# A change to a kernel

A Trainium2 kernel in raw Bass. Each change is traced through the code before it is run; then its result is given, and at the end why.

## The inputs

From the reference program:

~~~python
D_MODEL = 1024
BATCH = 1
SEQ = 512
DEPTH = 1
DEC_BATCH = 1
DEC_SEQ = 1024
PAST_LEN = 128
GRID_W = 64
D_CONV = 1024
CONV_K = 31
N_HEADS = 16
HEAD_DIM = 64
D_ATTN = N_HEADS * HEAD_DIM
WIN_ROWS_MAX = 8
WIN_COLS = 16
Q_COL_BLOCK = 16
K_COL_BAND = Q_COL_BLOCK + WIN_COLS
N_COL_BLOCKS = GRID_W // Q_COL_BLOCK
D_IN = 3 * D_CONV + 4 * D_ATTN + 2 * D_MODEL
RMS_EPS = 1e-6
LN_EPS = 1e-5
NEG_INF = -1e30
kernel_name = "gated_conformer_conv_neighbourhood_attn_encoder"
_drawn_inputs = setup_inputs
def setup_inputs(seed: int = 0) -> dict:
    key = jax.random.key(seed)
    ks = jax.random.split(key, 16)
    f32 = jnp.float32
    nrm = lambda k, shape, s: jax.random.normal(k, shape, f32) * s
    return {
        "x_prompt": nrm(ks[0], (BATCH, SEQ, D_MODEL), 1.0),
        "x_sample": nrm(ks[1], (DEC_BATCH, DEC_SEQ, D_MODEL), 1.0),
        "norm_g": 1.0 + nrm(ks[2], (DEPTH, D_MODEL), 0.02),
        "w_in": nrm(ks[3], (DEPTH, D_MODEL, D_IN), D_MODEL ** -0.5),
        "b_gate": nrm(ks[4], (DEPTH, 2 * D_MODEL), 0.01),
        "dw_w": nrm(ks[5], (DEPTH, CONV_K, D_CONV), CONV_K ** -0.5),
        "dw_b": nrm(ks[6], (DEPTH, D_CONV), 0.02),
        "ln_g": 1.0 + nrm(ks[7], (DEPTH, D_CONV), 0.02),
        "ln_b": nrm(ks[8], (DEPTH, D_CONV), 0.02),
        "w_pw_a": nrm(ks[9], (DEPTH, D_CONV, D_MODEL), D_CONV ** -0.5),
        "rpb": nrm(ks[10], (DEPTH, N_HEADS, 2 * WIN_ROWS_MAX - 1, 2 * WIN_COLS - 1), 0.1),
        "w_o_b": nrm(ks[11], (DEPTH, D_ATTN, D_MODEL), D_ATTN ** -0.5),
        "w_out": nrm(ks[12], (DEPTH, D_MODEL, D_MODEL), D_MODEL ** -0.5),
        "final_g": 1.0 + nrm(ks[13], (D_MODEL,), 0.02),
    }
def setup_inputs(seed=0):
    import zlib
    import numpy as np
    out = dict(_drawn_inputs(seed))
    spreads = {}
    factors = {'norm_g': 8.0,
     'b_gate': 42.54,
     'dw_b': 24.411,
     'ln_g': 39.284,
     'ln_b': 40.232,
     'rpb': 8.0,
     'final_g': 7.548}
    for name, (base, spread) in spreads.items():
        noise = np.random.default_rng([zlib.crc32(name.encode()), seed]).standard_normal(out[name].shape)
        drawn = base * np.exp(spread * noise) if base else spread * noise
        out[name] = __import__('jax').numpy.asarray(drawn.astype(out[name].dtype))
    for name, factor in factors.items():
        out[name] = (out[name] * factor).astype(out[name].dtype)
    return out
~~~

## The kernel

This version passes the check below. Parts that the changes do not touch are left out, as marked.

~~~python
import functools
from contextlib import ExitStack
import numpy as np
import concourse.bass as bass
from concourse import mybir
from concourse.alu_op_type import AluOpType as ALU
F32 = mybir.dt.float32
F32R = mybir.dt.float32r
BF16 = mybir.dt.bfloat16
ACT = mybir.ActivationFunctionType
P = 128
D = 1024
KT = D // P
PROMPT, SAMPLE = 512, 1024
TOK = PROMPT + SAMPLE
CH = 512
NCH = TOK // CH
NT = TOK // P
GRID = 64
HEADS, HD = 16, 64
PAIRS = HEADS // 2
TAPS = 31
PAD = TAPS // 2
ULEN = PAD + PROMPT + PAD + SAMPLE + PAD
CLEN = ULEN - 2 * PAD
QB = 16
BAND = 32
BAND_START = [0, 8, 24, 32]
JKIND = [0, 1, 1, 2]
SEG_ROWS = [8, 12, 12]
SEG_KEY0 = [0, 512, 512 + 4 * GRID]
SEG_RG = [0, 2, 3]
SEG_E0 = [4, 4, 0]
BLK = 24
BLOCKS = 12
MEAN_SLOT = 30
VAR_STEP = 9
X_SLOT = 4
KINDS = 9
KIND_OFF = [0, 256, 512, 768, 1152, 1536, 1920, 2304, 2688]
MASKLEN = 3072
RROWS, RCOLS = 23, 64
EROWS, ECOLS = 16, 48
NPAR = TAPS + 5
I_DWB, I_LNG, I_LNB, I_BGA, I_BGB = range(TAPS, NPAR)
C_A, C_GLU, C_ZA, C_Q, C_K, C_V, C_ZB, C_GA, C_GB = (KT * n for n in range(9))
G_PRO = 2 * NT
G_UNIT = G_PRO + 4 * NCH
G_UNIT1 = G_UNIT + 6 * NCH
G_YB = G_UNIT1 + 24 * (PAIRS - 2) + 6 * NCH
G_YA = G_YB + 24
G_OUT = G_YA + 24
S_PRO = 8
S_UNIT = S_PRO + 4
S_UNIT1 = S_UNIT + 6
S_YB = S_UNIT1 + 8 * (PAIRS - 2) + 6
S_YA = S_YB + 8
S_OUT = S_YA + 8
S_END = S_OUT + 8
T_ZB, T_ZA, T_GA, T_GB, T_A, T_GLU, T_Q, T_K, T_GA2, T_GB2 = range(10)
FIRST_UNIT = (T_ZB, T_ZA, T_A, T_GLU, T_Q, T_K)
UNIT = (T_ZB, T_ZA, T_GA, T_GB, T_A, T_GLU, T_Q, T_K)
LAST_UNIT = (T_ZB, T_ZA, T_GA, T_GB, T_GA2, T_GB2)
RMS_EPS, LN_EPS = 1e-6, 1e-5
BIG = 1e30
EARLY = 11
EARLY0 = 17
def wslot(s):
    if s < S_PRO + 1:
        return (0, 1, 2, 3, X_SLOT, 0, 1, 2, 3)[s]
    return s % 2 if s < S_YB else (s + 2) % 4
def spacing(i):
    return 2 if isinstance(i, int) else 3
def tiles_of(i):
    if isinstance(i, int):
        return FIRST_UNIT if i == 0 else LAST_UNIT
    return UNIT
def late_taps(i, slot):
    if isinstance(i, int) and i == 0:
        n, slot = TAPS - EARLY0, min(slot, 12)
        return range(EARLY0 + n * slot // 12, min(EARLY0 + n * (slot + 1) // 12, TAPS))
    n = TAPS - EARLY
    return range(EARLY + n * slot // BLK, EARLY + n * (slot + 1) // BLK)
def squares_at(step):
    n = step - 2
    return range(KT * n // (VAR_STEP - 2), KT * (n + 1) // (VAR_STEP - 2)) if 0 <= n < VAR_STEP - 2 else ()
def norms_at(step):
    n = step - VAR_STEP - 2
    return range(3 * n, 3 * n + 3) if 0 <= n < KT else ()
def h_tiles(j):
    return range(3 * j, min(3 * j + 3, KT))
def piece_done(s):
    return G_PRO + 3 * (s - S_PRO) + 3
def build(nc, x_prompt, x_sample, norm_g, w_in, b_gate, dw_w, dw_b, ln_g, ln_b, w_pw_a, rpb,
          w_o_b, w_out, final_g, masks, y_prompt, y_sample):
    with ExitStack() as ctx:
        def sb(name, shape, dt=F32):
            return ctx.enter_context(nc.sbuf_tensor(name, shape, dt))
        def sem(name):
            return ctx.enter_context(nc.semaphore(name))
        def scratch(name, shape):
            return nc.dram_tensor(name, shape, F32, kind="Internal").ap()
        xs = sb("xs", [P, KT, 2, TOK], F32R)
        ws = sb("ws", [P, 4, 2, D], F32R)
        raw = sb("raw", [P, 2, D])
        ident = sb("ident", [P, P])
        par = sb("par", [P, KT, NPAR])
        small = sb("small", [P, 37])
        qk = sb("qk", [P, 2, TOK], F32R)
        work = sb("work", [P, 17928])
        at = [0]
        def take(n):
            at[0] += n
            return work[:, at[0] - n:at[0]]
# ... lines 115 to 124 left out
        stage = take(3 * CH).rearrange("p (s n) -> p s n", s=3)
        cur = take(TAPS + 3)
        xt = work[:, 0:8 * D].rearrange("p (s d) -> p s d", s=8)
        junk = work[:, 8 * D:9 * D]
        ngb = work[:, 9 * D:10 * D]
        raw2 = work[:, 11520:11520 + 2 * D].rearrange("p (s d) -> p s d", s=2)
        msk32 = work[:, 11520:11520 + MASKLEN]
        prow = work[:, 14656:14656 + D]
        table = work[:, 0:RROWS * RCOLS]
        cs = work[:, 0:8 * TOK].rearrange("p (k t) -> p k t", k=8)
# ... lines 135 to 152 left out
        def wt(s, part):
            return spare[:, part, :] if wslot(s) == X_SLOT else ws[:, wslot(s), part, :]
        def raw_of(s):
            return raw2[:, s - 2, :] if s in (2, 3) else raw[:, s % 2, :]
        def home(k):
            return tb if k == KT - 1 else cs[:, k if k < KT - 2 else KT - 1, :]
# ... lines 159 to 161 left out
        var = small[:, 16:16 + NT]
        ones = par[:].rearrange("p k n -> p (k n)")[:, 0:P]
        mn = small[:, 24:28]
        rsum = small[:, 28:32]
# ... lines 166 to 169 left out
        pg = [ctx.enter_context(nc.psum_tensor(f"pg{i}", [P, CH], F32)) for i in range(2)]
        pS = [ctx.enter_context(nc.psum_tensor(f"pS{i}", [P, CH], F32)) for i in range(4)]
        pT = ctx.enter_context(nc.psum_tensor("pT", [P, CH], F32))
        pO = ctx.enter_context(nc.psum_tensor("pO", [P, CH], F32))
        pH = [pT, pO, pS[2], pS[3]]
        v_d = scratch("v_d", [TOK, D])
        tb_d = scratch("tb_d", [PAIRS, P, TOK])
# ... lines 177 to 182 left out
        x_in = [sem(f"x_in{t}") for t in range(8)]
        par_in, mask_in, tab_in = sem("par_in"), sem("mask_in"), sem("tab_in")
        const_ok, par_ps, par_ok = sem("const_ok"), sem("par_ps"), sem("par_ok")
        table0, rel_out = sem("table0"), sem("rel_out")
        mask_ok, pads_ok = sem("mask_ok"), sem("pads_ok")
        sq_ok, ms_ok, rstd_ok, xn_ok, ht_ps = (sem(n) for n in ("sq_ok", "ms_ok", "rstd_ok", "xn_ok", "ht_ps"))
        x_hi, x_lo = sem("x_hi"), sem("x_lo")
        w_ld = [sem(f"w_ld{i}") for i in range(2)]
        w_ld2 = [sem(f"w_ld2{i}") for i in range(2)]
        ng_in = sem("ng_in")
        w_hi, w_lo = sem("w_hi"), sem("w_lo")
        w_used = sem("w_used")
        g_done = sem("g_done")
# ... lines 196 to 218 left out
        def w_tile(w, col):
            return w.rearrange("(k p) c -> p k c", p=P)[:, :, bass.ds(col, P)]
        def w_rows(w, col, s):
            return w.rearrange("(k p) c -> p k c", p=P)[:, 2 * s:2 * s + 2, col:col + CH]
        w0 = w_in[0]
        def tok_rows(prompt, sample, t):
            if t < PROMPT // P:
                return prompt[0, t * P:(t + 1) * P, :]
            return sample[0, t * P - PROMPT:(t + 1) * P - PROMPT, :]
        def row_of(a, i):
            return a[bass.ds(i, 1)].rearrange("a p n -> (a p) n")
        def chunk(n):
            return slice(n * CH, (n + 1) * CH)
        def grp(i, gi):
            if isinstance(i, int):
                return grs((G_UNIT if i == 0 else G_UNIT1 + 24 * (i - 1)) + gi)
            g = G_UNIT1 - 24 + gi
            return g % 2, 24 * i + (g + 1), 12 * i + (g // 2 + 1)
        def s_of(i):
            return S_UNIT if isinstance(i, int) and i == 0 else S_UNIT1 - 8
        def grs(g):
            return g % 2, g + 1, g // 2 + 1
        def seg_of(b):
            return b // 4, b % 4
        def blk(i, b, h):
            return 24 * i + 2 * b + h + 1
        def keys_of(b):
            return SEG_ROWS[seg_of(b)[0]] * BAND
        def kind_of(b):
            s, j = seg_of(b)
            return 3 * s + JKIND[j]
        def buf(b, h):
            return 2 * (b % 2) + h
        def pair_at(i, slot):
            c, r = divmod(slot - 1, 2 * spacing(i))
            return c if r == 0 and 0 <= c <= BLOCKS // 2 else None
        def late_pair_at(i, slot):
            return pair_at(i, slot - 1) if slot >= 2 else None
        def transposed_at(i, slot, half):
            m = 4 * spacing(i)
            c, r = divmod(2 * slot + half - 2, m)
            t = r - (6 if spacing(i) == 3 else 4)
            if 0 <= t < 4 and 0 <= c < BLOCKS // 2:
                return 2 * c + t // 2, t % 2
            return None
        def after(eng, sm, count):
            if not isinstance(count, int) or count > 0:
                eng.wait_ge(sm, count)
        block = ctx.enter_context(nc.Block())
        @block.sync
        def _(sp):
            def piece(s, src, split):
                if split is not None:
                    sp.wait_ge(w_lo, split)
                dst = raw_of(s).rearrange("p (k c) -> p k c", k=src.shape[1])
                sp.dma_start(dst, src).then_inc((w_ld2 if s in (2, 3) else w_ld)[s % 2], 16)
            def piece_s(s, src):
                piece(s, src, s - 1 if s >= 6 else s - 3 if s >= 4 else None)
            def load_x(t):
                if t >= 8:
                    sp.wait_ge(ht_ps, 2 * (t - 8) + 2)
                sp.dma_start(xt[:, t % 8, :], tok_rows(x_prompt, x_sample, t)).then_inc(x_in[t % 8], 16)
            load_x(0)
            for s in range(4):
                piece_s(s, w_rows(w0, C_V * P, s))
                if s % 2:
                    load_x(1 + s // 2)
            for t in range(3, 8):
                load_x(t)
            for s in range(4, 6):
                piece_s(s, w_rows(w0, C_V * P + CH, s - 4))
            sp.wait_ge(w_lo, 4)
            sp.dma_start(msk32, masks).then_inc(mask_in, 16)
            for t in range(8, NT):
                load_x(t)
            for s in range(6, 8):
                piece_s(s, w_rows(w0, C_V * P + CH, s - 4))
            def load_rel(i, built, heads=(0, 1)):
                after(sp, bias_ok, built)
                for h in heads:
                    for r in range(8):
                        src = rel_d[bass.ds(2 * i + h, 1), :, 7 - r:7 - r + EROWS, :].rearrange("a c r k -> (a c) r k")
                        sp.dma_start(et[h][QB * r:QB * r + QB, :, :], src).then_inc(e_in[h], 16)
            def load_v(i, used):
                after(sp, pv_done, used)
                v4 = v_d.rearrange("(g r t) d -> r t g d", g=6, r=4)
                for j in range(4):
                    for r in range(4):
                        src = v4[r, BAND_START[j]:BAND_START[j] + BAND, :, bass.ds(i * P, P)]
                        sp.dma_start(vb[BAND * r:BAND * r + BAND, :, j, :], src).then_inc(v_in, 16)
            sp.wait_ge(x_lo, 3 * KT)
            sp.wait_ge(rel_out, 16 * QB)
            load_rel(0, 0, (0,))
            for s, c in ((8, C_A), (9, C_GLU), (10, C_Q), (11, C_K)):
                piece_s(s, w_tile(w0, c * P))
            for n in range(3):
                sp.wait_ge(st_out[n], 128)
            load_v(0, 0)
            sp.wait_ge(g_done, piece_done(S_PRO))
            load_rel(0, 0, (1,))
            for s, c in ((12, C_ZB), (13, C_ZA)):
                piece_s(s, w_tile(w0, c * P))
            def unit(i):
                col = {T_GA: C_GA - 1, T_GB: C_GB - 1, T_A: C_A + 1, T_GLU: C_GLU + 1, T_Q: C_Q + 1, T_K: C_K + 1,
                       T_GA2: C_GA, T_GB2: C_GB}
                tiles, last = tiles_of(i), isinstance(i, int) and i > 0
                ahead = [col[t] for t in tiles[2:]] + ([] if last else [C_ZB + 1, C_ZA + 1])
                for n, c in enumerate(ahead):
                    s = s_of(i) + n + 2
                    piece(s, w_tile(w0, i * P + c * P), 8 * i + (s - 1))
                    if n == len(ahead) - 3 and not last:
                        load_rel(i + 1, 18 * i + 18)
                    if n == len(ahead) - 2 and not last:
                        load_v(i + 1, BLOCKS * i + BLOCKS)
# ... lines 333 to 336 left out
            def piece_y(s):
                if s < S_OUT:
                    piece_s(s, w_tile(w_o_b[0] if s < S_YA else w_pw_a[0], (s - S_YB) % KT * P))
                else:
                    piece_s(s, w_rows(w_out[0], CH * ((s - S_OUT) // 4), (s - S_OUT) % 4))
            piece_y(S_YB)
            piece_y(S_YB + 1)
            sp.wait_ge(tb_out, 16 * (PAIRS - 1))
            sp.wait_ge(pv_done, BLOCKS * PAIRS)
            sp.wait_ge(tap_ok, TAPS * PAIRS)
            for k in range(7):
                sp.dma_start(home(k), tb_d[k]).then_inc(tbs_in, 16)
            piece_y(S_YB + 2)
            for n in range(3):
                sp.wait_ge(st_out[n], 128 + 48 * PAIRS)
            sp.wait_ge(tap_ok, TAPS * PAIRS)
            for e in range(2 * 24):
                ct, n = (e % 24) // NCH, e % NCH
# ... lines 355 to 366 left out
            piece_y(S_OUT + 3)
            sp.wait_ge(x_lo, 12 * KT)
            sp.dma_start(fg, final_g.rearrange("(a n) -> a n", a=1).to_broadcast([P, D])).then_inc(fg_in, 16)
            for e in range(2 * NT):
                c, t = e // NT, e % NT
# ... lines 372 to 382 left out
        def _(pool):
# ... lines 384 to 388 left out
            for t in range(NT):
                pool.wait_ge(ms_ok, t + 1)
                nc.gpsimd.tensor_tensor(rstd[:, t:t + 1], ssq[:, t:t + 1], half, ALU.pow).then_inc(rstd_ok, 1)
            pool.wait_ge(x_lo, 3 * KT)
            nc.gpsimd.memset(table[0:HEADS, :], 0.0).then_inc(table0, 1)
            pool.wait_ge(table0, 1)
# ... lines 395 to 400 left out
            def unit(i):
                for kd in range(KINDS):
                    for h in range(2):
# ... lines 404 to 410 left out
                        nc.gpsimd.tensor_tensor(
                            bt[:, 2 * (kd % 2) + h, 0:nk].rearrange("p (r c) -> p r c", c=BAND),
                            mask[:, KIND_OFF[kd]:KIND_OFF[kd] + nk].rearrange("p (r c) -> p r c", c=BAND),
                            e, ALU.subtract).then_inc(bias_ok, 1)
            unit(0)
            with pool.Fori(1, PAIRS) as i:
                unit(i)
            pool.wait_ge(c_out, 32 * PAIRS)
            for k in range(KT):
                pool.wait_ge(x_lo, 5 * KT + k + 1 if k < KT - 2 else 6 * KT)
                pool.dma_start(cs[:, k, :], c_d[k]).then_inc(c_in[k], 16)
            pool.wait_ge(var_ok, 1)
            nc.gpsimd.tensor_tensor(var, var, half.to_broadcast([P, NT]), ALU.pow).then_inc(rcol_ok, 1)
            def load_za(e):
                n, k = e // KT, e % KT
                pool.dma_start(tmp3[:, chunk(e % 3)], za_d[k, :, chunk(n)]).then_inc(za_in[e % 3], 16)
# ... lines 427 to 440 left out
            for t in range(NT):
                pool.wait_ge(fms, t + 1)
                nc.gpsimd.tensor_tensor(rsf[:, t % 2:t % 2 + 1], ssf[:, t % 2:t % 2 + 1], half,
                                        ALU.pow).then_inc(frs, 1)
        @block.scalar
        def _(act):
            def split_hi(s, loaded, free_sem, free):
                act.wait_ge((w_ld2 if s in (2, 3) else w_ld)[s % 2], loaded)
                if free_sem is not None:
                    act.wait_ge(free_sem, free)
                nc.scalar.activation(wt(s, 0), raw_of(s), ACT.Copy).then_inc(w_hi, 1)
            def split_s(s, free_sem=None, free=0):
                if 5 <= s < 8:
                    free_sem, free = w_used, s - 4
                elif s == 8:
                    free_sem, free = g_done, NT
                elif s == 9:
                    free_sem, free = w_used, 6
                elif s == 10:
                    free_sem, free = w_used, 5
                elif S_PRO + 2 < s < S_YB:
                    free_sem, free = g_done, piece_done(s - 2)
                elif S_YB <= s < S_YB + 2:
                    free_sem, free = qk_done, BLK * PAIRS
                elif S_YB + 2 <= s < S_OUT + 4:
                    free_sem, free = g_done, piece_done(s - 4)
                split_hi(s, 16 * (s // 2 + 1) if s < 2 else 16 if s < 4 else 16 * (s // 2), free_sem, free)
            for r, n, src in ((0, TAPS, dw_w[0]), (I_DWB, 1, dw_b[0:1, :]), (I_LNG, 1, ln_g[0:1, :]),
                              (I_LNB, 1, ln_b[0:1, :]), (I_BGA, 1, b_gate[0:1, 0:D]), (I_BGB, 1, b_gate[0:1, D:2 * D])):
                act.dma_start(prow[r:r + n, :], src).then_inc(par_in, 16)
            act.dma_start(ngb, norm_g[0:1, :].to_broadcast([P, D])).then_inc(ng_in, 16)
            def square(t):
                act.wait_ge(x_in[t % 8], 16 * (t // 8 + 1))
                if t:
                    act.wait_ge(sq_ok, t)
                nc.scalar.activation(junk, xt[:, t % 8, :], ACT.Square,
                                     accum_out=ssq[:, t:t + 1]).then_inc(sq_ok, 1)
            def h_hi(t):
                for hf in range(2):
                    act.wait_ge(ht_ps, 2 * t + hf + 1)
                    nc.scalar.activation(xs[:, 4 * hf:4 * hf + 4, 0, t * P:(t + 1) * P],
                                         pH[(2 * t + hf) % 4][:].rearrange("p (k n) -> p k n", k=4),
                                         ACT.Copy).then_inc(x_hi, 1)
            def take_v(g):
                b, done, out = grs(g)
                act.wait_ge(g_done, done)
                if g >= 3:
                    act.wait_ge(st_out[g % 3], 16 * (g // 3))
                nc.scalar.activation(stage[:, g % 3, :], pg[b][:], ACT.Copy, scale=0.5).then_inc(g_out[b], 1)
                act.wait_ge(g_out[b], out)
                t, c = g % NT, g // NT
                act.dma_start(v_d[t * P:(t + 1) * P, chunk(c)], stage[:, g % 3, :]).then_inc(st_out[g % 3], 16)
            square(0)
            split_s(0)
            split_s(1)
            square(1)
            h_hi(0)
            split_s(2)
            split_s(3)
            for t in range(NT):
                if t + 2 < NT:
                    square(t + 2)
                if t + 1 < NT:
                    h_hi(t + 1)
                    take_v(t)
                if t == 4:
                    split_s(4)
            for s in range(5, 8):
                split_s(s)
            take_v(NT - 1)
            for t in range(NT):
                take_v(NT + t)
                if t == 4:
                    split_s(8)
            split_s(9)
            def take_a(b, done, n):
                act.wait_ge(g_done, done)
                off = PAD + n * CH + (PAD if n else 0)
                nc.scalar.activation(u[:, off:off + CH], pg[b][:], ACT.Copy, scale=0.5).then_inc(g_out[b], 1)
            def take_q(b, done, n, before=None):
                act.wait_ge(g_done, done)
                if before is not None:
                    act.wait_ge(qk_done, before)
                nc.scalar.activation(q_hi[:, chunk(n)].rearrange("p (j r c) -> p j r c", j=4, c=QB),
                                     pg[b][:].rearrange("p (r j c) -> p j r c", j=4, c=QB),
                                     ACT.Copy).then_inc(qk_hi, 1)
            def take_k(b, done, n):
                act.wait_ge(g_done, done)
                nc.scalar.activation(k_hi[:, chunk(n)], pg[b][:], ACT.Copy,
                                     scale=-(HD ** -0.5)).then_inc(qk_hi, 1)
            act.wait_ge(pads_ok, 3)
# ... lines 532 to 546 left out
            def refill_hi(phase, n, src_of, scale):
                g_next = {1: G_YB, 2: G_YA, 3: G_OUT}[phase]
                act.wait_ge(g_done, g_next - NCH + n + 1)
                for k in range(KT):
                    if phase == 2:
                        act.wait_ge(ta_ok, KT * n + k + 1)
                    if phase == 3 and k == KT - 1:
                        b, _, out = grs(G_OUT - NCH + n)
                        act.wait_ge(g_out[b], out)
                    nc.scalar.activation(xs[:, k, 0, chunk(n)], src_of(k), ACT.Copy, scale=scale).then_inc(x_hi, 1)
            def refill_tb(n):
                if n == 0:
                    act.wait_ge(tbs_in, 16 * 7)
                    act.wait_ge(o_out, NCH * PAIRS)
                refill_hi(1, n, lambda k: home(k)[:, chunk(n)], 1.0)
            def unit(i):
# ... lines 563 to 565 left out
                def gate_bias(ct):
                    nc.scalar.activation(cur[:, TAPS + 1:TAPS + 3],
                                         par[:, bass.ds(ct, 1), I_BGA:I_BGA + 2].rearrange("p a n -> p (a n)"),
                                         ACT.Copy, scale=0.5).then_inc(curg_ok, 1)
                if not first:
                    gate_bias(i - 1)
                def evac(gi):
# ... lines 573 to 581 left out
                    if tile == T_A:
                        act.wait_ge(tap_ok, TAPS * i + TAPS)
                        take_a(b, done, n)
                        return
# ... lines 586 to 596 left out
                    else:
# ... lines 598 to 601 left out
                        if gi == 4 * NCH:
                            gate_bias(i)
                            act.wait_ge(curg_ok, i + 1)
                        g = TAPS + 1 + (order - 1) % 2
                        nc.scalar.activation(st, pg[b][:], ACT.Tanh, scale=0.5,
                                             bias=cur[:, g:g + 1]).then_inc(g_out[b], 1)
                def store(gi):
                    tile, n = tiles[gi // NCH], gi % NCH
                    dst, ct = {T_ZA: (za_d, i), T_GA: (ga_d, i - 1), T_GB: (gb_d, i - 1), T_GA2: (ga_d, i),
                               T_GB2: (gb_d, i)}[tile]
                    b, _, out = grp(i, gi)
                    act.wait_ge(g_out[b], out)
                    act.dma_start(row_of(dst, ct)[:, chunk(n)], stage[:, n, :]).then_inc(st_out[n], 16)
                def probs(b, h):
                    act.wait_ge(t_ok, blk(i, b, h))
                    x = buf(b, h)
                    t = tt[:, x, 0:keys_of(b)]
                    nc.scalar.activation(t, t, ACT.Exp, scale=-1.0, bias=mn[:, x:x + 1],
                                         accum_out=rsum[:, x:x + 1]).then_inc(p_exp, 1)
                def probs_t(b, h):
                    act.wait_ge(tr_done, blk(i, b, h))
                    after(act, pv_done, BLOCKS * i + max(b - 1, 0))
                    nk = keys_of(b)
                    nc.scalar.activation(pt[:, buf(b, h), 0:nk], pT[:, 0:nk], ACT.Copy).then_inc(pt_ok, 1)
                for slot in range(2 * NCH * len(tiles)):
                    gi, hf = slot // 2, slot % 2
# ... lines 628 to 646 left out
                    if slot == BLK + 1:
                        act.wait_ge(tap_ok, TAPS * i + TAPS)
                        act.dma_start(row_of(c_d, i)[:, 0:PROMPT], cv[:, 0:PROMPT]).then_inc(c_out, 16)
                        act.dma_start(row_of(c_d, i)[:, PROMPT:TOK], cv[:, PROMPT + PAD:CLEN]).then_inc(c_out, 16)
# ... lines 651 to 653 left out
                    if last and slot == MEAN_SLOT + 1:
                        for m in range(NCH):
                            act.wait_ge(sum_ps, m + 1)
                            act.wait_ge(c_out, 32 * PAIRS)
                            nc.scalar.activation(lnB[:, chunk(m)], pS[m % 2][:], ACT.Copy, scale=1.0 / D).then_inc(mu_ok, 1)
                    if last and pos == 5 and hf == 1 and n >= 1:
                        refill_tb(n - 1)
# ... lines 661 to 668 left out
            def layernorm(step):
# ... lines 670 to 677 left out
                if step == VAR_STEP:
                    act.wait_ge(sum_ps, NCH + 1)
                    nc.scalar.activation(var, pS[1][:, 0:NT], ACT.Copy, scale=1.0 / D, bias=LN_EPS).then_inc(var_ok, 1)
                if step == VAR_STEP + 1:
                    for n in range(NCH):
                        act.wait_ge(sum_ps, NCH + n + 2)
                        nc.scalar.activation(lnB[:, chunk(n)], pS[n % 2][:], ACT.Copy).then_inc(lnr_ok, 1)
                for e in norms_at(step):
                    n, k = e // KT, e % KT
# ... lines 687 to 691 left out
            def store_m(gi):
                b, _, out = grs(G_YB + gi)
                act.wait_ge(g_out[b], out)
                act.dma_start(m_d[gi // NCH, :, chunk(gi % NCH)], gated[:, gi % 2, :]).then_inc(m_out[gi % 2], 16)
# ... lines 696 to 714 left out
            for e in range(2 * NT):
                c, t = e // NT, e % NT
                b, _, out = grs(G_OUT + e)
                act.wait_ge(g_out[b], out)
                src = res[:, t, :] if c == 0 else yst[:, t % 2, CH:D]
                acc = ssq[:, t:t + 1] if c == 0 else rstd[:, t:t + 1]
                if e:
                    act.wait_ge(fsq, e)
                nc.scalar.activation(sqj, src, ACT.Square, accum_out=acc).then_inc(fsq, 1)
                if e == NT - 2:
                    for j in range(3):
# ... lines 726 to 733 left out
            act.dma_start(tok_rows(y_prompt, y_sample, NT - 1), yst[:, (NT - 1) % 2, :]).then_inc(
                y_out[(NT - 1) % 2], 16)
            for b in range(2):
                act.wait_ge(y_out[b], 16 * NT // 2)
        @block.vector
        def _(dve):
            def split_lo(s, hi):
                dve.wait_ge(w_hi, hi)
                nc.vector.tensor_tensor(wt(s, 1), raw_of(s), wt(s, 0).bitcast(F32), ALU.subtract).then_inc(w_lo, 1)
            def split_s(s):
                split_lo(s, s + 1)
            def refill_lo(phase, n, src_of, scale):
                for k in range(KT):
                    dve.wait_ge(x_hi, 24 * phase + KT * n + k + 1)
                    nc.vector.scalar_tensor_tensor(xs[:, k, 1, chunk(n)], src_of(k), scale,
                                                   xs[:, k, 0, chunk(n)].bitcast(F32), ALU.mult,
                                                   ALU.subtract).then_inc(x_lo, 1)
            def mean_square_x(t):
                dve.wait_ge(sq_ok, t + 1)
                nc.vector.tensor_scalar(ssq[:, t:t + 1], ssq[:, t:t + 1], 1.0 / D, RMS_EPS, ALU.mult,
                                        ALU.add).then_inc(ms_ok, 1)
            def normalise(t):
                if t == 0:
                    dve.wait_ge(ng_in, 16)
                dve.wait_ge(rstd_ok, t + 1)
                x = xt[:, t % 8, :]
                nc.vector.scalar_tensor_tensor(x, x, rstd[:, t:t + 1], ngb, ALU.mult, ALU.mult).then_inc(xn_ok, 1)
            def h_lo(t):
                for hf in range(2):
                    dve.wait_ge(x_hi, 2 * t + hf + 1)
                    nc.vector.tensor_tensor(xs[:, 4 * hf:4 * hf + 4, 1, t * P:(t + 1) * P],
                                            pH[(2 * t + hf) % 4][:].rearrange("p (k n) -> p k n", k=4),
                                            xs[:, 4 * hf:4 * hf + 4, 0, t * P:(t + 1) * P].bitcast(F32),
                                            ALU.subtract).then_inc(x_lo, 1)
            mean_square_x(0)
            split_s(0)
            normalise(0)
            split_s(1)
            mean_square_x(1)
            h_lo(0)
            split_s(2)
            normalise(1)
            split_s(3)
            for t in range(1, NT):
                if t + 1 < NT:
                    mean_square_x(t + 1)
                h_lo(t)
                if t + 1 < NT:
                    normalise(t + 1)
                if t == 5:
                    split_s(4)
                    dve.wait_ge(par_ps, 1)
                    nc.vector.tensor_copy(par[:].rearrange("p k n -> p (k n)"), pS[0][:, 0:KT * NPAR]).then_inc(par_ok, 1)
            dve.wait_ge(mask_in, 16)
            nc.vector.tensor_copy(mask, msk32).then_inc(mask_ok, 1)
            dve.wait_ge(mask_ok, 1)
            nc.vector.memset(u[:, 0:PAD], 0.0).then_inc(pads_ok, 1)
            nc.vector.memset(u[:, PAD + PROMPT:2 * PAD + PROMPT], 0.0).then_inc(pads_ok, 1)
            nc.vector.memset(u[:, ULEN - PAD:ULEN], 0.0).then_inc(pads_ok, 1)
            for s in range(5, 10):
                split_s(s)
            def load_taps(ct, before):
                after(dve, tap_ok, before)
                if isinstance(ct, int) and ct == 0:
                    dve.wait_ge(par_ok, 1)
                nc.vector.tensor_copy(cur[:, 0:TAPS + 1], par[:, bass.ds(ct, 1), 0:TAPS + 1].rearrange(
                    "p a n -> p (a n)")).then_inc(cur_ok, 1)
            def tap(i, k):
                if k == 0:
                    dve.wait_ge(u_ok, 3 * i + 3)
                    dve.wait_ge(cur_ok, i + 1)
                    after(dve, c_out, 32 * i)
                    nc.vector.tensor_scalar(cv[:, 0:CLEN], u[:, 0:CLEN], cur[:, 0:1], cur[:, TAPS:TAPS + 1],
                                            ALU.mult, ALU.add).then_inc(tap_ok, 1)
                else:
                    dve.wait_ge(tap_ok, TAPS * i + k)
                    nc.vector.scalar_tensor_tensor(cv[:, 0:CLEN], u[:, k:k + CLEN], cur[:, k:k + 1],
                                                   cv[:, 0:CLEN], ALU.mult, ALU.add).then_inc(tap_ok, 1)
            def add_conv(i):
                dve.wait_ge(tap_ok, TAPS * i + TAPS)
                if isinstance(i, int) and i == 0:
                    nc.vector.tensor_copy(csum[:, 0:CLEN], cv[:, 0:CLEN]).then_inc(csum_ok, 1)
                else:
                    dve.wait_ge(csum_ok, i)
                    nc.vector.tensor_tensor(csum[:, 0:CLEN], csum[:, 0:CLEN], cv[:, 0:CLEN], ALU.add).then_inc(csum_ok, 1)
            def norm_constants():
                nc.vector.tensor_copy(lnh.rearrange("p (n k) -> p k n", n=2),
                                      par[:, :, I_LNG:I_LNB + 1]).then_inc(lnh_ok, 1)
                dve.wait_ge(lnh_ok, 1)
                dve.wait_ge(curg_ok, PAIRS)
                nc.vector.memset(ones, 1.0).then_inc(ones_ok, 1)
            def glu(ga, out, n):
                dve.wait_ge(g_out[ga[0]], ga[2])
                dve.wait_ge(g_out[out[0]], out[2])
                off = PAD + n * CH + (PAD if n else 0)
                nc.vector.scalar_tensor_tensor(u[:, off:off + CH], stage[:, n, :], 1.0, u[:, off:off + CH], ALU.add,
                                               ALU.mult).then_inc(u_ok, 1)
            def take_q_lo(b, hi, n):
                dve.wait_ge(qk_hi, hi)
                nc.vector.tensor_tensor(q_lo[:, chunk(n)].rearrange("p (j r c) -> p j r c", j=4, c=QB),
                                        pg[b][:].rearrange("p (r j c) -> p j r c", j=4, c=QB),
                                        q_hi[:, chunk(n)].bitcast(F32).rearrange("p (j r c) -> p j r c", j=4, c=QB),
                                        ALU.subtract).then_inc(g_out[b], 1)
            def take_k_lo(b, hi, n):
                dve.wait_ge(qk_hi, hi)
                nc.vector.scalar_tensor_tensor(k_lo[:, chunk(n)], pg[b][:], -(HD ** -0.5),
                                               k_hi[:, chunk(n)].bitcast(F32), ALU.mult,
                                               ALU.subtract).then_inc(g_out[b], 1)
            load_taps(0, 0)
            split_s(10)
# ... lines 844 to 857 left out
            def unit(i):
# ... lines 859 to 861 left out
                def scores(b, h):
                    nk, x = keys_of(b), buf(b, h)
                    dve.wait_ge(qk_done, blk(i, b, h))
                    dve.wait_ge(bias_ok, 18 * i + (2 * kind_of(b) + h + 1))
                    after(dve, tr_done, 24 * i + max(blk(0, b - 2, h), 0))
                    dve.nop(nofuse=True)
                    nc.vector.tensor_tensor_reduce(
                        out=tt[:, x, 0:nk], in0=pS[x][:, 0:nk], in1=bt[:, 2 * (kind_of(b) % 2) + h, 0:nk], scale=1.0,
                        scalar=3e38, op0=ALU.add, op1=ALU.min, accum_out=mn[:, x:x + 1]).then_inc(t_ok, 1)
                def probs(b, h):
                    x = buf(b, h)
                    t = tt[:, x, 0:keys_of(b)]
                    dve.wait_ge(p_exp, blk(i, b, h))
                    nc.vector.reciprocal(rinv[:, x:x + 1], rsum[:, x:x + 1]).then_inc(inv_ok, 1)
                    dve.wait_ge(inv_ok, blk(i, b, h))
                    nc.vector.tensor_scalar(t, t, rinv[:, x:x + 1], None, ALU.mult).then_inc(p_ok, 1)
                def take_o(s):
                    dve.wait_ge(pv_done, BLOCKS * i + (4 * s + 4))
                    bz, _, oz = grp(i, s)
                    dve.wait_ge(g_out[bz], oz)
                    z = tb[:, chunk(s)].rearrange("p (r j c) -> p j r c", j=4, c=QB)
                    o = pO[:].rearrange("p (j r c) -> p j r c", j=4, c=QB)
                    nc.vector.tensor_tensor(z, o, z, ALU.mult).then_inc(o_out, 1)
# ... lines 885 to 902 left out
                for slot in range(slots):
# ... lines 904 to 932 left out
                    if not last and slot == BLK + 1:
                        load_taps(i + 1, TAPS * i + TAPS)
                    if not last and slot >= slots - EARLY:
                        tap(i + 1, slot - (slots - EARLY))
# ... lines 937 to 941 left out
            def refill_tb(n):
                refill_lo(1, n, lambda k: home(k)[:, chunk(n)], 1.0)
# ... lines 944 to 947 left out
            def layernorm(step):
                for k in squares_at(step):
                    if k == 0:
                        dve.wait_ge(mu_ok, 3)
                    dve.wait_ge(c_in[k], 16)
                    nc.vector.tensor_tensor(cs[:, k, :], cs[:, k, :], lnB, ALU.subtract).then_inc(dev, 1)
                    if k >= 2:
                        add_square(k - 1)
                if step == VAR_STEP:
                    add_square(KT - 1)
                if step == VAR_STEP + 1:
                    dve.wait_ge(rcol_ok, 1)
                    nc.vector.tensor_tensor(diag, ident[:].unsqueeze(1).to_broadcast([P, NT, P]),
                                            var.unsqueeze(2).to_broadcast([P, NT, P]), ALU.mult).then_inc(diag_ok, 1)
                for e in norms_at(step):
                    n, k = e // KT, e % KT
# ... lines 964 to 967 left out
            def add_square(k):
                dve.wait_ge(sq_a, k + 1)
                if k >= 2:
                    dve.wait_ge(sq_v, k - 1)
                nc.vector.tensor_tensor(lnA, lnA, tmp3, ALU.add).then_inc(sq_v, 1)
# ... lines 973 to 1006 left out
            def finish(t):
                dve.wait_ge(frs, t + 1)
                r = rsf[:, t % 2:t % 2 + 1]
                nc.vector.scalar_tensor_tensor(yst[:, t % 2, 0:CH], res[:, t, :], r, fg[:, 0:CH], ALU.mult,
                                               ALU.mult).then_inc(y_ok, 1)
                nc.vector.scalar_tensor_tensor(yst[:, t % 2, CH:D], yst[:, t % 2, CH:D], r, fg[:, CH:D], ALU.mult,
                                               ALU.mult).then_inc(y_ok, 1)
            def mean_square(t):
                dve.wait_ge(fsq, NT + t + 1)
                s = ssf[:, t % 2:t % 2 + 1]
                nc.vector.tensor_tensor(s, ssq[:, t:t + 1], rstd[:, t:t + 1], ALU.add).then_inc(fmid, 1)
                dve.wait_ge(fmid, t + 1)
                nc.vector.tensor_scalar(s, s, 1.0 / D, RMS_EPS, ALU.mult, ALU.add).then_inc(fms, 1)
# ... lines 1020 to 1041 left out
        def _(pe):
            PASSES = ((1, 0), (0, 1), (0, 0))
            def half_group(b, s, n, hf, ready=None, midway=None):
                for k in range(4 * hf, 4 * hf + 4):
                    if k % 4 == 2 and midway is not None:
                        midway()
                    if ready is not None:
                        pe.wait_ge(x_lo, ready + k + 1)
                    for wpart, xpart in PASSES:
                        last = nc.tensor.matmul(pg[b][:], wt(s, wpart)[:, k * P:(k + 1) * P],
                                                xs[:, k, xpart, chunk(n)], start=(k == 0 and wpart == 1),
                                                stop=(k == KT - 1 and (wpart, xpart) == (0, 0)))
                return last
            def token_group(g, s0, t, phase, first, midway=None):
                b = g % 2
                if g >= 2:
                    pe.wait_ge(g_out[b], g // 2)
                for k in range(KT):
                    if t == 0 and k % 2 == 0:
                        pe.wait_ge(w_lo, s0 + k // 2 + 1)
                    if k == 4 and midway is not None:
                        h_t(midway)
                    if first:
                        pe.wait_ge(x_lo, 2 * t + k // 4 + 1 if phase == 0 else 24 * phase + KT * (t // 4) + k + 1)
                    for xpart, wpart in PASSES:
                        last = nc.tensor.matmul(pg[b][:], xs[:, k, xpart, t * P:(t + 1) * P],
                                                wt(s0 + k // 2, wpart)[:, chunk(k % 2)], start=(k == 0 and xpart == 1),
                                                stop=(k == KT - 1 and (xpart, wpart) == (0, 0)))
                    if t == NT - 1 and k in (1, 3, 5):
                        last.then_inc(w_used, 1)
                last.then_inc(g_done, 1)
            def h_t(t):
                pe.wait_ge(xn_ok, t + 1)
                for hf in range(2):
                    if 2 * t + hf >= 4:
                        pe.wait_ge(x_lo, 2 * t + hf - 3)
                    for k in range(4):
                        last = nc.tensor.transpose(pH[(2 * t + hf) % 4][:, k * P:(k + 1) * P],
                                                   xt[:, t % 8, (4 * hf + k) * P:(4 * hf + k + 1) * P], ident[:])
                    last.then_inc(ht_ps, 1)
            def params():
                pe.wait_ge(par_in, 16 * 6)
                for k in range(KT):
                    last = nc.tensor.transpose(pS[0][:, k * NPAR:(k + 1) * NPAR], prow[0:NPAR, k * P:(k + 1) * P],
                                               ident[0:NPAR, 0:NPAR])
                last.then_inc(par_ps, 1)
            pe.wait_ge(const_ok, 3)
            h_t(0)
            for t in range(NT):
                token_group(t, 0, t, 0, True, t + 1 if t + 1 < NT else None)
                if t == 3:
                    params()
            for t in range(NT):
                token_group(NT + t, 4, t, 0, False)
            for m in range(4):
                for n in range(NCH):
                    g = G_PRO + NCH * m + n
                    if n == 0:
                        pe.wait_ge(w_lo, S_PRO + m + 1)
                    pe.wait_ge(g_out[g % 2], g // 2)
                    half_group(g % 2, S_PRO + m, n, 0)
                    half_group(g % 2, S_PRO + m, n, 1).then_inc(g_done, 1)
            def column_sums(part, taken):
                for n in range(NCH):
                    if n == 2:
                        pe.wait_ge(taken, 1)
                    nc.tensor.matmul(pS[n % 2][:], ones, part(n), start=True, stop=True).then_inc(sum_ps, 1)
            def unit(i):
                tiles = tiles_of(i)
                def scores(b):
                    s, j = seg_of(b)
                    nk = keys_of(b)
                    if b == 0:
                        for gi in (-2, -1):
                            bank, _, out = grp(i, gi)
                            pe.wait_ge(g_out[bank], out)
                    after(pe, t_ok, 24 * i + 4 * (b // 2))
                    for qpart, kpart in ((q_lo, k_hi), (q_hi, k_lo), (q_hi, k_hi)):
                        for h in range(2):
                            rows = slice(HD * h, HD * h + HD)
                            q = qpart[rows, s * CH + j * P:s * CH + (j + 1) * P]
                            k = kpart[rows, SEG_KEY0[s]:SEG_KEY0[s] + SEG_ROWS[s] * GRID].rearrange(
                                "p (r c) -> p r c", c=GRID)[:, :, BAND_START[j]:BAND_START[j] + BAND]
                            mm = nc.tensor.matmul(pS[buf(b, h)][:, 0:nk], q, k, start=qpart is q_lo, stop=kpart is k_hi and qpart is q_hi)
                            if kpart is k_hi and qpart is q_hi:
                                mm.then_inc(qk_done, 1)
                def transposes(b, h):
                    pe.wait_ge(p_ok, blk(i, b, h))
                    after(pe, pt_ok, blk(i, b, h) - 1)
                    for c in range(keys_of(b) // P):
                        mm = nc.tensor.transpose(pT[:, c * P:(c + 1) * P], tt[:, buf(b, h), c * P:(c + 1) * P], ident[:])
                    mm.then_inc(tr_done, 1)
# ... lines 1134 to 1147 left out
                for slot in range(2 * NCH * len(tiles)):
# ... lines 1149 to 1164 left out
                    if hf == 0:
                        if n == 0:
                            pe.wait_ge(w_lo, 8 * i + (s + 1))
                        pe.wait_ge(g_out[bank], out - 1)
                    if tiles is LAST_UNIT and slot == MEAN_SLOT:
# ... lines 1170 to 1179 left out
            for phase, g0, s0 in ((1, G_YB, S_YB), (2, G_YA, S_YA)):
                for gi in range(24):
                    tile, n = gi // NCH, gi % NCH
                    g, s = g0 + gi, s0 + tile
                    if phase == 1 and gi == VAR_STEP + 1:
                        pe.wait_ge(sq_v, KT - 1)
                        pe.wait_ge(mu_ok, 3)
                        for t in range(NT):
                            mm = nc.tensor.matmul(pS[1][:, t:t + 1], lnA[:, t * P:(t + 1) * P], ones[:, 0:1],
                                                  start=True, stop=True)
                        mm.then_inc(sum_ps, 1)
# ... lines 1191 to 1193 left out
                    if n == 0:
                        pe.wait_ge(w_lo, s + 1)
                    pe.wait_ge(g_out[g % 2], g // 2)
                    ready = 24 * phase + KT * n if tile == 0 else None
# ... lines 1198 to 1219 left out
INPUTS = ["x_prompt", "x_sample", "norm_g", "w_in", "b_gate", "dw_w", "dw_b", "ln_g", "ln_b", "w_pw_a", "rpb",
          "w_o_b", "w_out", "final_g"]
def kernel(**inputs):
# ... lines 1223 to 1226 left out
    for name in INPUTS + ["masks"]:
        a = window_masks() if name == "masks" else np.ascontiguousarray(inputs[name])
        arrays[f"in_{name}"] = a
        args.append(nc.dram_tensor(f"in_{name}", a.shape, mybir.dt.from_np(a.dtype), kind="ExternalInput").ap())
    for name, n in (("y_prompt", PROMPT), ("y_sample", SAMPLE)):
        args.append(nc.dram_tensor(name, (1, n, D), F32, kind="ExternalOutput").ap())
# ... lines 1233 to 1236 left out
~~~

## The check

Each version is built for the chip and then run in the instruction-level simulator with its race detector on. The run must end, and the outputs must be finite and agree with the reference within bounds. A version can fail by a data race, a semaphore race, a deadlock, NaN or inf, wrong values, a read of memory that it has not written, or a refusal by the build. The simulator fills memory that was never written with NaN and refuses most reads of bytes that still belong to an earlier tile.

## Change 1, to the kernel above

~~~diff
--- before.py
+++ after.py
@@ -279,18 +279,23 @@
                     sp.wait_ge(ht_ps, 2 * (t - 8) + 2)
                 sp.dma_start(xt[:, t % 8, :], tok_rows(x_prompt, x_sample, t)).then_inc(x_in[t % 8], 16)
             load_x(0)
-            for s in range(4):
+            sp.dma_start(ngb, norm_g[0:1, :].to_broadcast([P, D])).then_inc(ng_in, 16)
+            for s in range(2):
                 piece_s(s, w_rows(w0, C_V * P, s))
-                if s % 2:
-                    load_x(1 + s // 2)
-            for t in range(3, 8):
+            load_x(1)
+            for s in range(2, 4):
+                piece_s(s, w_rows(w0, C_V * P, s))
+            for t in range(2, 8):
                 load_x(t)
             for s in range(4, 6):
                 piece_s(s, w_rows(w0, C_V * P + CH, s - 4))
+            for t in range(8, NT):
+                load_x(t)
             sp.wait_ge(w_lo, 4)
             sp.dma_start(msk32, masks).then_inc(mask_in, 16)
-            for t in range(8, NT):
-                load_x(t)
+            for r, n, src in ((0, TAPS, dw_w[0]), (I_DWB, 1, dw_b[0:1, :]), (I_LNG, 1, ln_g[0:1, :]),
+                              (I_LNB, 1, ln_b[0:1, :]), (I_BGA, 1, b_gate[0:1, 0:D]), (I_BGB, 1, b_gate[0:1, D:2 * D])):
+                sp.dma_start(prow[r:r + n, :], src).then_inc(par_in, 16)
             for s in range(6, 8):
                 piece_s(s, w_rows(w0, C_V * P + CH, s - 4))
             def load_rel(i, built, heads=(0, 1)):
@@ -465,22 +470,17 @@
                 elif S_YB + 2 <= s < S_OUT + 4:
                     free_sem, free = g_done, piece_done(s - 4)
                 split_hi(s, 16 * (s // 2 + 1) if s < 2 else 16 if s < 4 else 16 * (s // 2), free_sem, free)
-            for r, n, src in ((0, TAPS, dw_w[0]), (I_DWB, 1, dw_b[0:1, :]), (I_LNG, 1, ln_g[0:1, :]),
-                              (I_LNB, 1, ln_b[0:1, :]), (I_BGA, 1, b_gate[0:1, 0:D]), (I_BGB, 1, b_gate[0:1, D:2 * D])):
-                act.dma_start(prow[r:r + n, :], src).then_inc(par_in, 16)
-            act.dma_start(ngb, norm_g[0:1, :].to_broadcast([P, D])).then_inc(ng_in, 16)
             def square(t):
                 act.wait_ge(x_in[t % 8], 16 * (t // 8 + 1))
                 if t:
                     act.wait_ge(sq_ok, t)
                 nc.scalar.activation(junk, xt[:, t % 8, :], ACT.Square,
                                      accum_out=ssq[:, t:t + 1]).then_inc(sq_ok, 1)
-            def h_hi(t):
-                for hf in range(2):
-                    act.wait_ge(ht_ps, 2 * t + hf + 1)
-                    nc.scalar.activation(xs[:, 4 * hf:4 * hf + 4, 0, t * P:(t + 1) * P],
-                                         pH[(2 * t + hf) % 4][:].rearrange("p (k n) -> p k n", k=4),
-                                         ACT.Copy).then_inc(x_hi, 1)
+            def h_hi(t, hf):
+                act.wait_ge(ht_ps, 2 * t + hf + 1)
+                nc.scalar.activation(xs[:, 4 * hf:4 * hf + 4, 0, t * P:(t + 1) * P],
+                                     pH[(2 * t + hf) % 4][:].rearrange("p (k n) -> p k n", k=4),
+                                     ACT.Copy).then_inc(x_hi, 1)
             def take_v(g):
                 b, done, out = grs(g)
                 act.wait_ge(g_done, done)
@@ -492,16 +492,18 @@
                 act.dma_start(v_d[t * P:(t + 1) * P, chunk(c)], stage[:, g % 3, :]).then_inc(st_out[g % 3], 16)
             square(0)
             split_s(0)
+            h_hi(0, 0)
             split_s(1)
+            h_hi(0, 1)
             square(1)
-            h_hi(0)
             split_s(2)
             split_s(3)
             for t in range(NT):
                 if t + 2 < NT:
                     square(t + 2)
                 if t + 1 < NT:
-                    h_hi(t + 1)
+                    for hf in range(2):
+                        h_hi(t + 1, hf)
                     take_v(t)
                 if t == 4:
                     split_s(4)
@@ -758,39 +760,42 @@
                 dve.wait_ge(rstd_ok, t + 1)
                 x = xt[:, t % 8, :]
                 nc.vector.scalar_tensor_tensor(x, x, rstd[:, t:t + 1], ngb, ALU.mult, ALU.mult).then_inc(xn_ok, 1)
-            def h_lo(t):
-                for hf in range(2):
-                    dve.wait_ge(x_hi, 2 * t + hf + 1)
-                    nc.vector.tensor_tensor(xs[:, 4 * hf:4 * hf + 4, 1, t * P:(t + 1) * P],
-                                            pH[(2 * t + hf) % 4][:].rearrange("p (k n) -> p k n", k=4),
-                                            xs[:, 4 * hf:4 * hf + 4, 0, t * P:(t + 1) * P].bitcast(F32),
-                                            ALU.subtract).then_inc(x_lo, 1)
+            def h_lo(t, hf):
+                dve.wait_ge(x_hi, 2 * t + hf + 1)
+                nc.vector.tensor_tensor(xs[:, 4 * hf:4 * hf + 4, 1, t * P:(t + 1) * P],
+                                        pH[(2 * t + hf) % 4][:].rearrange("p (k n) -> p k n", k=4),
+                                        xs[:, 4 * hf:4 * hf + 4, 0, t * P:(t + 1) * P].bitcast(F32),
+                                        ALU.subtract).then_inc(x_lo, 1)
             mean_square_x(0)
+            normalise(0)
             split_s(0)
-            normalise(0)
+            h_lo(0, 0)
             split_s(1)
+            h_lo(0, 1)
             mean_square_x(1)
-            h_lo(0)
+            normalise(1)
             split_s(2)
-            normalise(1)
             split_s(3)
             for t in range(1, NT):
                 if t + 1 < NT:
                     mean_square_x(t + 1)
-                h_lo(t)
+                for hf in range(2):
+                    h_lo(t, hf)
                 if t + 1 < NT:
                     normalise(t + 1)
                 if t == 5:
                     split_s(4)
-                    dve.wait_ge(par_ps, 1)
-                    nc.vector.tensor_copy(par[:].rearrange("p k n -> p (k n)"), pS[0][:, 0:KT * NPAR]).then_inc(par_ok, 1)
             dve.wait_ge(mask_in, 16)
             nc.vector.tensor_copy(mask, msk32).then_inc(mask_ok, 1)
             dve.wait_ge(mask_ok, 1)
             nc.vector.memset(u[:, 0:PAD], 0.0).then_inc(pads_ok, 1)
             nc.vector.memset(u[:, PAD + PROMPT:2 * PAD + PROMPT], 0.0).then_inc(pads_ok, 1)
             nc.vector.memset(u[:, ULEN - PAD:ULEN], 0.0).then_inc(pads_ok, 1)
-            for s in range(5, 10):
+            for s in range(5, 8):
+                split_s(s)
+            dve.wait_ge(par_ps, 1)
+            nc.vector.tensor_copy(par[:].rearrange("p k n -> p (k n)"), pS[0][:, 0:KT * NPAR]).then_inc(par_ok, 1)
+            for s in range(8, 10):
                 split_s(s)
             def load_taps(ct, before):
                 after(dve, tap_ok, before)
@@ -1089,8 +1094,7 @@
             h_t(0)
             for t in range(NT):
                 token_group(t, 0, t, 0, True, t + 1 if t + 1 < NT else None)
-                if t == 3:
-                    params()
+            params()
             for t in range(NT):
                 token_group(NT + t, 4, t, 0, False)
             for m in range(4):
~~~

### Trace

1. The hunks in order.
 - SP: the `ngb` load comes right after `load_x(0)`. The order becomes pieces 0, 1, x1, pieces 2, 3, x2..x7, pieces 4, 5, x8..x11, then `msk32`, then the six `prow` loads (`par_in`), then pieces 6, 7.
 - ACT: its seven DMA issues are gone. `h_hi` takes a half. The opening is square(0), split 0, h_hi(0,0), split 1, h_hi(0,1), square(1), split 2, split 3.
 - DVE: `h_lo` takes a half. The opening is mean_square_x(0), normalise(0), split 0, h_lo(0,0), split 1, h_lo(0,1), mean_square_x(1), normalise(1), split 2, split 3. The `par_ps` wait and the `par` copy move from t == 5 to between split 7 and split 8.
 - PE: `params()` moves from after group 3 to after group 11.

2. Does the opening form a cycle? DVE's mean_square_x(0) needs sq_ok 1, which ACT gives first. normalise(0) needs ng_in 16, issued second on SP with no wait, and rstd_ok 1 from Pool. It increments xn_ok to 1. PE's h_t(0) then needs only const_ok and xn_ok 1, and raises ht_ps to 1 and 2. ACT's split 0 needs w_ld[0] 16, and h_hi(0,0) needs ht_ps 1. DVE's split 0 needs w_hi 1, and h_lo(0,0) needs x_hi 1. Split 1 needs w_hi 2 and h_lo(0,1) needs x_hi 2. All of these precede their waiters in ACT's order, so there is no cycle.

3. Next, DVE's mean_square_x(1) needs sq_ok 2, from square(1), which ACT runs after h_hi(0,1) and with x1 loaded. normalise(1) gives xn_ok 2. PE group 0 waits `w_lo` 1 at k = 0, 2 at k = 2 and 3 at k = 4, then runs h_t(1). w_lo 3 comes from split 2, after normalise(1), and neither needs PE beyond h_t(0). The k = 6 wait is w_lo 4, from split 3. Group 0 therefore finishes.

4. Semaphore values after the interleave: x_hi and x_lo are still raised once per (t, hf), in order. For t = 0 they read 1, 2. For t = 5, hf = 1, `2 * t + hf + 1` is 12. For t = 11 the last is 24 = 3*KT. w_hi and w_lo still count s + 1. Since x_* and w_* are separate semaphores, interleaving them changes no threshold.

5. Do the SP loads still respect the buffers? Piece 4 waits w_lo 1 and piece 5 waits w_lo 2, so `raw` is free. load_x(8) waits ht_ps 2 and load_x(11) waits ht_ps 8, which is h_t(3), issued inside group 2. Group 2 needs w_lo 4 (pieces 0..3, all issued earlier) and x_lo up to 6, so no later SP item. The square and the normalise of an old slot precede its transpose by xn_ok. Closed.

6. `msk32` (11520..14592) overlaps `raw2` (11520..13568). `sp.wait_ge(w_lo, 4)` still stands directly before it, and w_lo 4 means splits 2 and 3 have read `raw2` on DVE, each behind w_hi on ACT. `prow` is 14656..15680, outside both and outside `ngb` (9216..10240). The first six loads into it have disjoint rows: 0..30, 31, 32, 33, 34, 35.

7. `par_in` is six DMAs of 16. PE waits 96, the full sum, so partial completions cannot satisfy it. The Trainium skill's DMA page says that only the full count proves the data landed; this wait meets that. `ng_in` is one DMA, waited at 16.

8. Can DVE's later wait for `par_ps` hang? It sits after split 7. ACT's splits 5, 6, 7 wait w_used 1, 2, 3, raised in group t = 11 at k = 1, 3, 5, before `params()`. ACT reaches them after take_v(10), which needs g_done 11. Piece 6 waits w_lo 5 and piece 7 waits w_lo 6, both before the `par_ps` wait. Group 11 needs g_out from take_v(9), also earlier. `params()` needs par_in 96, whose issue waits only for ht_ps 8 and w_lo 4. It then gives par_ps 1. Split 8 needs w_hi 9, which ACT gives in the second loop at t = 4, later than group 11. No cycle.

9. Does PE's second loop need DVE past `par_ps`? It waits w_lo 5..8, i.e. splits 4..7. All of them are ahead of that wait. Closed.

10. PSUM: `params()` writes pS[0]. `pH` uses pT, pO, pS[2], pS[3], and the groups use pg. The first later printed PE write to pS[0] is in the units' scores, needing w_lo and q_lo steps that DVE issues after the `par` copy. The copy is behind par_ps 1. No bank is shared by two engines at once.

11. Readers of `par`: `load_taps(0, 0)` comes after splits 8 and 9 on DVE and waits par_ok 1, so the copy is complete. `gate_bias` is for later units. `ones` aliases `par` but is set only in norm_constants.

12. Does anything newly run while `prow` is still live? Before, the mask copy and the three memsets of `u` followed the par_ps wait on DVE; now they precede it. Also x_lo 24, which comes from h_t(11) inside group 10, now precedes `params()`. It opens Pool's `table` memset at 0..1472 and, after rel_out, SP's head-0 load into `et`; mask_ok may open `bt` writes. The question is whether `u`, `mask`, `et` or `bt` touches 14656..15680.

13. The takes are left out, so the positions are inferred only. The memsets wait mask_ok, which suggests that `u` lies over `msk32`. With u = 1581 and cv = 1551 words from 11520 the end is 14652, next to prow's 14656. `cv` is stored by the `c_out` DMA with no wait in SP's later loads of `cs` (0..12288), which agrees with `cv` above 12288. On that reading the `u` pads end near 13101 and what follows at 14656 would be `tb` or `csum`, used from the units on. `mask` would sit below 11520, since its copy source is `msk32`. The printed lines do not prove this, and they show no overlap either.

14. `stage` was already written by take_v(0..2) while `prow` was live in the old order, so it is disjoint. `spare`, the target of split 4, is left out. Before, ACT wrote it after g_done 5, behind params. Its 2048 words would not fit between `prow` and the stage end, nor elsewhere free in `work` beside xt, and its float32r use suggests another tensor. No printed line puts it on `prow`.

15. The moved DMAs are plain same-dtype copies, `ngb`'s with a broadcast source, legal from SP. The transposes keep shapes [36, 128] against ident[0:36, 0:36].

16. Weighing: every wait chain closes and every count agrees. The riskiest new access is the pad and mask writing before `par_ps`, together with the `et` load gated by x_lo 24, while `prow` waits for `params()`. The pads close by the inferred placement behind `mask_ok`; the others rest on the layout left out. The forecast is a pass, with a data race on `prow` as the remaining possibility.

Verdict before the run: it passes the check (chance of passing: 82 in 100).

### Result

The version passed the check. It also gave the right result on a Trainium2 chip.

## Why change 1 passed

A near version deadlocked:

~~~text
DeadlockException: Deadlock detected!
simulate(): machine quiescent with 33 timeline(s) still parked — deadlock:
  core 0 I-1156: parked on SemWait { wait: SyncWait { sync_type: semaphore, id: 126, ant_name: Some("w_ld1"), wait_mode: sem_ge_imm, wait_value: Some(48), wait_reg: None }, receive_overhead_ns: 4 }
  core 0 I-2662: parked on SemWait { wait: SyncWait { sync_type: semaphore, id: 112, ant_name: Some("par_ps"), wait_mode: sem_ge_imm, wait_value: Some(1), wait_reg: None }, receive_overhead_ns: 7 }
[cut]
~~~

From that version to this one:

~~~diff
--- before.py
+++ after.py
@@ -292,10 +292,11 @@
             for t in range(8, NT):
                 load_x(t)
-            for s in range(6, 8):
-                piece_s(s, w_rows(w0, C_V * P + CH, s - 4))
+            sp.wait_ge(w_lo, 4)
             sp.dma_start(msk32, masks).then_inc(mask_in, 16)
             for r, n, src in ((0, TAPS, dw_w[0]), (I_DWB, 1, dw_b[0:1, :]), (I_LNG, 1, ln_g[0:1, :]),
                               (I_LNB, 1, ln_b[0:1, :]), (I_BGA, 1, b_gate[0:1, 0:D]), (I_BGB, 1, b_gate[0:1, D:2 * D])):
                 sp.dma_start(prow[r:r + n, :], src).then_inc(par_in, 16)
+            for s in range(6, 8):
+                piece_s(s, w_rows(w0, C_V * P + CH, s - 4))
             def load_rel(i, built, heads=(0, 1)):
                 after(sp, bias_ok, built)
@@ -785,6 +786,4 @@
                 if t == 5:
                     split_s(4)
-            dve.wait_ge(par_ps, 1)
-            nc.vector.tensor_copy(par[:].rearrange("p k n -> p (k n)"), pS[0][:, 0:KT * NPAR]).then_inc(par_ok, 1)
             dve.wait_ge(mask_in, 16)
             nc.vector.tensor_copy(mask, msk32).then_inc(mask_ok, 1)
@@ -793,5 +792,9 @@
             nc.vector.memset(u[:, PAD + PROMPT:2 * PAD + PROMPT], 0.0).then_inc(pads_ok, 1)
             nc.vector.memset(u[:, ULEN - PAD:ULEN], 0.0).then_inc(pads_ok, 1)
-            for s in range(5, 10):
+            for s in range(5, 8):
+                split_s(s)
+            dve.wait_ge(par_ps, 1)
+            nc.vector.tensor_copy(par[:].rearrange("p k n -> p (k n)"), pS[0][:, 0:KT * NPAR]).then_inc(par_ok, 1)
+            for s in range(8, 10):
                 split_s(s)
             def load_taps(ct, before):
~~~

The place most easily broken is SP's issue order around the moved `prow` loads. `params()` waits `par_in` for 96. Piece 7 waits `w_lo` 6, which only DVE's split 5 can raise, and split 5 stands behind `dve.wait_ge(mask_in, 16)`. Here SP issues `msk32` and the six `prow` loads after `sp.wait_ge(w_lo, 4)` and before pieces 6 and 7. Splits 0 to 3 meet that wait early, so neither `msk32` nor a `prow` load stands behind piece 7.

The near version put pieces 6 and 7 first on SP and the `par_ps` wait before split 5 on DVE. Piece 7 then waited for split 5, split 5 for `par_ps`, `par_ps` for `par_in`, and `par_in` for loads queued behind piece 7. The message fits: `w_ld1` at 48 is ACT's split 7 waiting for that piece (16 * (7 // 2)), and `par_ps` at 1 is DVE. The SP wait itself is in the part cut.

The SP order is the essential half. Moving only the DVE copy would leave a cycle through `mask_in`; moving only the SP loads breaks the printed chain (neither run). The deciding rule, that each engine's waits block its later instructions, is in the code's queues and shown by the message. Before the change ACT issued the `prow` loads with no wait ahead.

The trace in hindsight. The forecast was right. Step 8 decided it: it follows `par_in` to `w_lo` 4 and `ht_ps` 8 and sets pieces 6 and 7 (`w_lo` 5 and 6) ahead of the `par_ps` wait, with step 6 placing `sp.wait_ge(w_lo, 4)`. It did not state that `mask_in` also stands before split 5, so `msk32` must precede piece 7 too. Steps 12, 13 and 14 rest on left-out placements: `u`, `mask` and `spare` against `prow` were guessed, and `et` and `bt` were left open. The clean run shows no race there in the simulator, though it does not confirm the guessed addresses.

To carry over. When loads move from one engine's queue to another that also carries buffer-recycling loads, follow each blocking wait now ahead of them and check that its increment does not come from an instruction standing behind a wait for those same loads.
